# A change to a kernel

A Trainium2 kernel in raw Bass. Each change is traced through the code before it is run; then its result is given, and at the end why.

## The inputs

From the reference program:

~~~python
D_MODEL = 1024
BATCH = 1
SEQ = 512
DEPTH = 2
N_META = 16
BLOCK_Q = 128
MIX_WIDTH = D_MODEL // 2
V_HEAD_DIM = 64
MLA_HEADS = MIX_WIDTH // V_HEAD_DIM
QK_NOPE_DIM = 64
QK_ROPE_DIM = 32
QK_HEAD_DIM = QK_NOPE_DIM + QK_ROPE_DIM
Q_LORA_RANK = 3 * D_MODEL // 8
KV_LORA_RANK = D_MODEL // 4
ROPE_BASE = 10000.0
CONV_WIDTH = MIX_WIDTH
CONV_K = 3
S5_WIDTH = MIX_WIDTH
S5_GROUP = 16
S5_GROUPS = S5_WIDTH // S5_GROUP
S5_STATE = 64
N_BRANCH = 3
D_FF = 128 * ((8 * D_MODEL // 3 + 127) // 128)
ALPHA = (2.0 * DEPTH) ** 0.25
BETA = (8.0 * DEPTH) ** -0.25
LN_EPS = 1e-5
RMS_EPS = 1e-6
IN_SPLITS = (Q_LORA_RANK, KV_LORA_RANK, QK_ROPE_DIM, CONV_WIDTH, CONV_WIDTH, CONV_WIDTH, S5_WIDTH, N_BRANCH * D_MODEL)
D_IN = sum(IN_SPLITS)
kernel_name = "hybrid_mla_shortconv_s5_deepnorm_macaron"
~~~

The reference program's inputs, by name, type and shape:

~~~text
x: float32 [1, 512, 1024]
meta: float32 [16, 1024]
ffn1_w_gate: float32 [2, 1024, 2816]
ffn1_w_up: float32 [2, 1024, 2816]
ffn1_w_down: float32 [2, 2816, 1024]
ln1_g: float32 [2, 1024]
ln1_b: float32 [2, 1024]
w_in: float32 [2, 1024, 5792]
mla_q_norm_g: float32 [2, 384]
mla_w_uq: float32 [2, 384, 768]
mla_kv_norm_g: float32 [2, 256]
mla_w_ukv: float32 [2, 256, 1024]
mla_w_o: float32 [2, 512, 1024]
conv_w: float32 [2, 3, 512]
conv_b: float32 [2, 512]
conv_w_out: float32 [2, 512, 1024]
s5_a_re: float32 [2, 32, 64]
s5_a_im: float32 [2, 32, 64]
s5_log_dt: float32 [2, 32]
s5_b_re: float32 [2, 32, 64, 16]
s5_b_im: float32 [2, 32, 64, 16]
s5_c_re: float32 [2, 32, 16, 64]
s5_c_im: float32 [2, 32, 16, 64]
s5_d: float32 [2, 32, 16]
s5_w_glu: float32 [2, 512, 512]
s5_b_glu: float32 [2, 512]
s5_w_out: float32 [2, 512, 1024]
w_o: float32 [2, 1024, 1024]
ln2_g: float32 [2, 1024]
ln2_b: float32 [2, 1024]
ffn2_w_gate: float32 [2, 1024, 2816]
ffn2_w_up: float32 [2, 1024, 2816]
ffn2_w_down: float32 [2, 2816, 1024]
ln3_g: float32 [2, 1024]
ln3_b: float32 [2, 1024]
~~~

## The kernel

This version passes the check below. Parts that the changes do not touch are left out, as marked.

~~~python
import numpy as np
import concourse.bass as bass
from concourse import mybir
from contextlib import ExitStack
P = 128
D_MODEL, SEQ, DEPTH, N_META = 1024, 512, 2, 16
L = SEQ + N_META
HALF = L // 2
TB = 3
SUM_AT = 272
MIX = D_MODEL // 2
HEADS, NOPE, ROPE, VDIM = 8, 64, 32, 64
# ... lines 13 to 19 left out
KD, NF, MT = D_MODEL // P, D_FF // P, MIX // P
# ... lines 21 to 24 left out
KT = [(i * P, min(P, L - i * P)) for i in range((L + P - 1) // P)]
NQ = len(KT)
EDGE = KT[-1][1]
QT = [(0, EDGE)] + [(EDGE + i * P, P) for i in range(NQ - 1)]
EDGE_AT = 400
VREG = (NQ - 1) * P
PV_AT = [0, 352, L]
# ... lines 32 to 43 left out
PARTS = [(0, 6), (6, 8), (14, 8)]
PART_AT = [sum(2 * nf + KD for _, nf in PARTS[:n]) for n in range(len(PARTS))]
FFN_CH = 2 * NF + len(PARTS) * KD
WHOLE = KD // 2
FFN_TAKES = (len(PARTS) - 1) * KD + WHOLE
TAKES = 2 * FFN_TAKES + WHOLE
HALF_BANK = [(0, 2, 1, 3), (0, 2, 0, 2)]
# ... lines 51 to 159 left out
def build(nc, t):
# ... lines 161 to 164 left out
    with ctx:
# ... lines 166 to 214 left out
        small, _ = new("softmax_cols", [P, 4, 2 * NQ])
# ... lines 216 to 221 left out
        glf = at("hid_rest", [P, 8, L], f32, U(8))
        z = at("ln_in", [P, KD, L], f32, U(16))
        cl = at("s5_out", [P, TC, 2, 512], f32, cl_at)
        lfS = at("s5_in_states", [P, 2, PAIRS, GROUP, TC], f32, end(2 * PAIRS * GROUP * TC))
        bcomp = at("s5_b_own", [P, 2, PAIRS * GROUP], f32, U(43))
        lfT = at("s5_in", [P, 2, PAIRS, P], f32, lfT_at)
        turns = [at(n, [P, PAIRS, NC], f32, U(k)) for n, k in (("s5_turns_re", 24), ("s5_turns_im", 26))]
        ug = at("s5_u", [P, TC, MT, NC], f32, U(0))
        X = at("s5_state", [P, 2, PAIRS, NC], f32, U(4))
        u8 = at("s5_u_stacked", [P, 8, MT, NC], f32, U(8))
        zh = at("conv_hi", [P, MT, L], f32r, U(8))
        zl = at("conv_lo", [P, MT, L], f32r, U(12))
        zlf = at("conv_rest", [P, MT, L], f32, U(12))
        cql = at("cq_lo", [P, 3, L], f32r, U(16))
        cqf = at("cq_raw", [P, 3, L], f32, U(16))
        kvl = at("ckv_lo", [P, 2 * L + P], f32r, U(19))
        kvf = at("ckv_raw", [P, 2, L], f32, U(19))
        kvo = U(19) + (2 * L + P) * 4
        decays = at("s5_decays", [P, PAIRS, NC], f32, kvo)
        kvh = at("ckv_hi", [P, 2 * L + P], f32r, kvo)
        cqh = at("cq_hi", [P, 3, L], f32r, U(24))
        back = [at(f"s5_back{n}", [P, 2, HALF], f32, U(k)) for n, k in enumerate((11, 15))]
        K = at("s5_toeplitz", [P, MT, TC, P], f32, lfT_at)
        yh = at("s5_y_hi", [P, MT, L], f32r, U(41))
        yl = at("s5_y_lo", [P, MT, L], f32r, U(45))
        mh = at("mix_hi", [P, KD, L], f32r, U(36))
        ml = at("mix_lo", [P, KD, L], f32r, U(0))
        mlf = at("mix_rest", [P, KD, L], f32, U(0))
        sh = at("s5_hi", [P, MT, L], f32r, U(8))
        oh = at("att_hi", [P, MT, L], f32r, U(12))
        sl = at("s5_lo", [P, MT, L], f32r, U(28))
        slf = at("s5_rest", [P, MT, L], f32, U(28))
        ol = at("att_lo", [P, MT, L], f32r, U(32))
        olf = at("att_rest", [P, MT, L], f32, U(32))
        V = at("v", [P, NQ, HEADS * VDIM], f32, U(36))
        PT = at("probs_T", [P, NQ, L], f32, U(41))
        pr = at("probs", [P, 2, L], f32, U(46))
        qT = at("q", [P, 2, L], f32, U(48))
        kT = at("k", [P, 2, L], f32, U(50))
        vb = at("v_head", [P, 2, NQ, VDIM], f32, stat_off + 3 * UNIT)
        conv_u = at("conv_u", [P, L + 2], f32, stat_off + UNIT)
        s5p = at("s5_params", [P, 12, PAIRS], f32, stat_off)
        tmp = at("s5_tmp", [P, 4, 512], f32, stat_off)
        turned_hi = at("turned_hi", [P, 4, KD // 2, HALF], f32r, U(24))
        turned_lo = at("turned_lo", [P, 4, KD // 2, HALF], f32r, U(32))
        turned_raw = at("turned_raw", [P, 4, KD // 2, HALF], f32, U(32))
        w_pair = at("w_pair", [P, 2, 2, 8 * P], f32, U(40))
        w_sum = at("w_sum", [P, 4, HALF_SLOT], f32, U(48))
        kept = at("crossed_first", [P, HALF], f32, stat_off)
        part_sum = [at(f"crossed_sum{n}", [P, HALF], f32, stat_off + o) for n, o in enumerate((UNIT // 2, 2 * UNIT))]
        beside = [kr[:, 0:HALF_SLOT], *(stat[:, k, 0:HALF_SLOT] for k in (3, 4))]
        def sums_of(g):
            return [w_sum[:, 0], *(beside if g % 2 else (w_sum[:, k] for k in range(1, 4)))]
        def copy_bank(g, k):
            return ps[:, 4 * (g % 2) + (1, 3, 2)[k], 0:HALF_SLOT]
        def copied_at(l, n, k):
            return (l * len(BESIDE) + BESIDE.index(n)) * 3 + (k + 1)
        def form_of(l, c):
            g, k = IS_FORM[c]
            g += l * N_CROSS
            wp, (s1, s2, s3, s4) = w_pair[:, g % 2], sums_of(g)
            return (s1, wp[:, 0, 0:HALF_SLOT], s2, s3, wp[:, 0, HALF_SLOT:8 * P], wp[:, 1, HALF_SLOT:8 * P], s4)[k]
        ghf, yhf, ohf, shf, mhf = (v.bitcast(f32) for v in (gh, yh, oh, sh, mh))
        kvh3, kvl3 = (v[:, 0:2 * L].rearrange("p (k t) -> p k t", k=2) for v in (kvh, kvl))
        ps = ctx.enter_context(nc.psum_tensor("ps", [P, 8, 512], f32))
        apart = lambda k, sp=EVERY: ps[:, 2 * k:2 * k + 2, 0:sp.half]
        def pair(k, sp=EVERY):
            if sp.one_bank:
                return ps[:, 2 * k, :].rearrange("p (h t) -> p h t", h=2)
            return apart(k, sp)
        two = lambda ap: ap.rearrange("p (h t) -> p h t", h=2)
        HALVES = [slice(0, HALF), slice(HALF, L)]
        def own_pair(i, b):
            return 2 + i % 2
        def beside_pair(i, b):
            return 3 - i % 2
        def q_pair(i, b):
            return 3 if (i, b) == (0, 0) else own_pair(i, 0) if b else own_pair(i - 1, 1)
        def k_pair(i):
            return 1 if i == 0 else beside_pair(i - 1, 1)
        def o_bank(i, b, part):
            return 2 * (own_pair(i, b) if b else beside_pair(i, b)) + part
        def edge(b, j):
            bank, c0 = (1, EDGE_AT) if j == NQ - 1 else (2 + (NQ * b + j) % 2, j * P)
            return ps[0:EDGE, bank, c0:c0 + min(QT[j][1], 32)]
        def sem(name):
            return ctx.enter_context(nc.semaphore(name))
        w_loaded = [sem(f"w_loaded{s}") for s in range(RAW)]
        w_rounded, w_split, chunk_done = sem("w_rounded"), sem("w_split"), sem("chunk_done")
        const_in, out_written = sem("const_in"), sem("out_written")
        x_ready = [sem("x_ready_a"), sem("x_ready_b")]
        z_half = [sem("z_half_a"), sem("z_half_b")]
        half_done, ln_dev, ln_root = sem("half_done"), sem("ln_dev"), sem("ln_root")
        ln_out = [sem("ln_out_a"), sem("ln_out_b")]
        pair_in = [sem(f"pair_in{k}") for k in range(KD // 2)]
        rest_in = [sem(f"rest_in{k}") for k in range(2)]
        par_in, s5p_in, b_in, c_in = sem("par_in"), sem("s5p_in"), sem("b_in"), sem("c_in")
        dve_step, passed = sem("dve_step"), sem("passed")
        silu_done, hid_done = sem("silu_done"), sem("hid_done")
        z_taken, ln_sums, ln_stat = sem("z_taken"), sem("ln_sums"), sem("ln_stat")
        ln_square = sem("ln_square")
        ln_mean, ln_var, ln_scaled, ln_hi = sem("ln_mean"), sem("ln_var"), sem("ln_scaled"), sem("ln_hi")
        ln_wide = sem("ln_wide")
        dt_done, trig_in, trig_done, s5_half = sem("dt_done"), sem("trig_in"), sem("trig_done"), sem("s5_half")
        m1_taken, lf_ready, lf_turned, lf_taken, cl_ready, f_ready = (
            sem("m1_taken"), sem("lf_ready"), sem("lf_turned"), sem("lf_taken"), sem("cl_ready"), sem("f_ready"))
        kr_taken = sem("kr_taken")
        u_stacked, rms_taken = sem("u_stacked"), sem("rms_taken")
        f_taken, scan_done, conv_taken, conv_hi, conv_done = (sem("f_taken"), sem("scan_done"), sem("conv_taken"),
                                                              sem("conv_hi_done"), sem("conv_done"))
        rms_sums, rms_stat, rms_sd, rms_scaled, rms_hi, lat_ready = (
            sem("rms_sums"), sem("rms_stat"), sem("rms_sd"), sem("rms_scaled"), sem("rms_hi"),
            sem("lat_ready"))
        k_zero, k_ready, k_taken, y_ready, y_taken, gelu_done, yh_done, y_split = (
            sem("k_zero"), sem("k_ready"), sem("k_taken"), sem("y_ready"), sem("y_taken"), sem("gelu_done"),
            sem("yh_done"), sem("y_split"))
        glu_sig, glu_out = sem("glu_sig"), sem("glu_out")
        kr_done, kr_set, v_done, v_taken = sem("kr_done"), sem("kr_set"), sem("v_done"), sem("v_taken")
        q_copied, k_copied, q_ready, vb_done = (sem("q_copied"), sem("k_copied"),
                                                          sem("q_ready"), sem("vb_done"))
        k_beside = sem("k_beside")
        w_swapped, conv_sig, conv_mul = sem("w_swapped"), sem("conv_sig"), sem("conv_mul")
        s_split, o_split = sem("s_split"), sem("o_split")
        s_done, nb_ready, p_exp, p_ready, t_done, pt_done, pv_done, o_done = (
            sem("s_done"), sem("nb_ready"), sem("p_exp"), sem("p_ready"), sem("t_done"), sem("pt_done"),
            sem("pv_done"), sem("o_done"))
        gate_sig, merge_mul, mix_rest, mix_hi_done, mix_done = (sem("gate_sig"), sem("merge_mul"), sem("mix_rest_done"),
                                                                sem("mix_hi_done"), sem("mix_done"))
        pair_loaded = [sem(f"w_pair_loaded{n}") for n in range(2)]
        sum_made, first_kept, crossed_step = sem("w_sum_made"), sem("crossed_first_kept"), sem("crossed_step")
        hid_made, hid_rounded, block_copied = sem("hid_made"), sem("hid_rounded"), sem("block_copied")
        turned_made, turned_hi_done, turned_ready = sem("turned_made"), sem("turned_hi_done"), sem("turned_ready")
        ones_set, first_hi, table_set = sem("ones_set"), sem("first_hi"), sem("table_set")
        block = ctx.enter_context(nc.Block())
        def wait_apart(eng, s, value):
            eng.wait_ge(s, value)
            eng.sem_inc(passed, 1)
        def loop(eng, start, end):
            eng.sem_inc(passed, 1)
            return eng.Fori(start, end)
        def takes_at(l, which, part):
            return l * TAKES + (0, FFN_TAKES, FFN_TAKES + WHOLE)[which] + part * KD
        def done_at(l, c):
            return l * CH + (c + 1 + SLOTS)
        @block.sync
        def _(sp):
            def load(l, c, it_chunks, ncols, src, k):
                wait_apart(sp, w_split, it_chunks + raw_free(l, c))
                dst = w_raw[:, raw_of(c), 0:ncols].rearrange("p (k m) -> p k m", k=k)
                sp.dma_start(dst, src).then_inc(w_loaded[raw_of(c)], 16)
            def rows(w, l, r0, nk, c0, nm):
                return w[ds(l, 1), r0:r0 + nk * P, ds(c0, nm)].rearrange("a (k p) m -> p (a k) m", p=P)
            def load_q(l, c, it_chunks, h):
                wait_apart(sp, w_split, it_chunks + raw_free(l, c))
                dst = w_raw[:, raw_of(c), 0:3 * P].rearrange("p (k m) -> p k m", k=3)
                uq, rot = t["mla_w_uq"], ROPE // 2
                sp.dma_start(dst[:, :, 0:QKD], rows(uq, l, 0, 3, h * QKD, QKD)).then_inc(w_loaded[raw_of(c)], 16)
                for n in range(2):
                    sp.dma_start(dst[:, :, QKD + n * rot:QKD + (n + 1) * rot],
                                 rows(uq, l, 0, 3, h * QKD + (NOPE + (1 - n) * rot), rot)).then_inc(w_swapped, 16)
            def load_k(l, c, it_chunks, h):
                wait_apart(sp, w_split, it_chunks + raw_free(l, c))
                dst = w_raw[:, raw_of(c), 0:2 * P].rearrange("p (k m) -> p k m", k=2)
                for n, done in enumerate((w_loaded[raw_of(c)], k_beside)):
                    sp.dma_start(dst[:, :, n * NOPE:(n + 1) * NOPE],
                                 rows(t["mla_w_ukv"], l, 0, 2, (h + n) * P, NOPE)).then_inc(done, 16)
            def load_kr(l, c):
# ... lines 389 to 433 left out
            for l in range(DEPTH):
                ffn(l, B_FFN1, t["ffn1_w_gate"], t["ffn1_w_up"], t["ffn1_w_down"])
                w_in = t["w_in"]
                for n, c0 in enumerate([C_U + P * k for k in range(MT)] + [P * k for k in range(5)]):
                    load(l, B_M1 + n, 0, 8 * P, rows(w_in, l, 0, KD, c0, P), KD)
                load_kr(l, B_M1 + N_M1 - 1)
                for m in range(MT):
                    for n, c0 in enumerate((C_XBAR, C_C, C_B)):
                        load(l, B_CONV + 3 * m + n, 0, 8 * P, rows(w_in, l, 0, KD, c0 + P * m, P), KD)
# ... lines 443 to 478 left out
        def _(pool):
# ... lines 480 to 497 left out
            def norm(l, which, c0):
                root(l, which, 0)
                if l * 3 + which < 3 * DEPTH - 1:
                    for n in range(SLOTS):
                        split(l, c0 + n)
# ... lines 503 to 529 left out
        def _(pe):
# ... lines 531 to 542 left out
            def product(out, c, k0, hi, lo, n_tiles, first, last, m=P, at=0, split=None, halves=(0, 1), behind=(),
                        sp=EVERY):
                for n, (w, x) in enumerate(((w_hi, hi), (w_hi, lo), (w_lo, hi))):
# ... lines 546 to 549 left out
                    for k in range(n_tiles):
                        wk = held(w, c, (at + k) * m, (at + k + 1) * m)
                        for dst, tokens in columns(out[0:m], sp, halves):
                            ins = nc.tensor.matmul(dst, wk, x[:, k0 + k, tokens],
                                                   start=first and k == 0 and n == 0,
                                                   stop=last and k == n_tiles - 1 and n == 2)
                return ins
            def by_tiles(l, outs, c, hi, lo, ready, n0, nk=KD, halves=(0, 1), free=(), at_tile=None, then=None,
                         sp=EVERY, rests_last=False):
                for k in range(nk):
                    if k == at_tile:
                        then()
                    for j, out in enumerate(outs):
# ... lines 563 to 566 left out
                        if j == 0:
                            pe.wait_ge(ready, n0 + (k + 1))
# ... lines 569 to 606 left out
            def layer_norm_sums(n, h):
                pe.wait_ge(ln_sums, n * 3 + (h + 3))
                sp = norm_span(n)
                for src, bank in ((stat[:, 1], 4 + h), (stat[:, 2], 6 + h)):
                    for j in range(sp.blocks):
                        t0 = sp.halves[h].start + j * sp.tok
                        ins = nc.tensor.matmul(ps[0:sp.tok, bank, SUM_AT + j:SUM_AT + j + 1], src[:, t0:t0 + sp.tok],
                                               ones[:, 0:1], start=True, stop=True)
                    ins.then_inc(ln_stat, 1)
            def spread(n, h, src, bank):
                sp = norm_span(n)
                for j in range(sp.blocks):
                    ins = nc.tensor.transpose(ps[:, bank, j * sp.tok:(j + 1) * sp.tok],
# ... lines 620 to 628 left out
            def last_tiles(l, which, c, hi, lo, nk):
# ... lines 630 to 632 left out
                for h in range(2):
                    for d in range(WHOLE, KD):
# ... lines 635 to 639 left out
                        bank = HALF_BANK[h][d - WHOLE]
                        for p, (w, x) in enumerate(((w_hi, hi), (w_hi, lo), (w_lo, hi))):
# ... lines 642 to 645 left out
                            for k in range(nk):
                                ins = nc.tensor.matmul(ps[:, bank, 0:sp.half], held(w, c + d, k * P, (k + 1) * P),
# ... lines 648 to 654 left out
            def crossed(l, unit, banks, free):
# ... lines 656 to 660 left out
                def form(n, bank, xs, start):
                    rounded(l, c + n)
                    for i, (w, x) in enumerate(((w_hi, xs[0]), (w_hi, xs[1]), (w_lo, xs[0]))):
                        if i == 2:
                            split_ready(l, c + n)
                        for k in range(KD // 2):
                            ins = nc.tensor.matmul(ps[:, banks + bank, 0:sp.half], held(w, c + n, k * P, (k + 1) * P), x[:, k],
# ... lines 668 to 713 left out
            def gate_up(l, bu, n0, t0, part, nf):
                if part:
                    pe.wait_ge(z_taken, t0 + 1)
                with loop(pe, 1 if part == 0 else 0, nf // 2) as i:
                    for j in range(2):
                        c = bu + 2 * j
                        rounded(l, c, i * 4)
                        pe.wait_ge(silu_done, n0 + i * 2 + (j + 1))
# ... lines 722 to 724 left out
                        pe.wait_ge(hid_done, n0 + i * 2 + (j + 1))
                        product(pair(2 * j + 1), c + 1, 0, xh, xl, KD, True, True, split=(l, c + 1, i * 4)).then_inc(chunk_done, 1)
            def ffn(l, b0, w):
                x0 = l * 24 + w * 16
                sp = stream(l) if w else EVERY
                for part, ((f0, nf), at_) in enumerate(zip(PARTS, PART_AT)):
                    bu, bd = b0 + at_, b0 + (DOWN_AT[part] if w else at_ + 2 * nf)
                    n0 = (l * 2 + w) * NF + f0
                    t0 = takes_at(l, 2 * w, part)
                    if part == 0:
                        pe.wait_ge(silu_done, n0 + 2)
                        pe.wait_ge(hid_done, n0 + 2)
                        first_products(l, bu, x0, l * 3 + (1 if w else -1))
                    if w:
                        for q in range(1 if part == 0 else 0, nf // 2):
                            crossed_group(l, part, q, n0 + 2 * q, t0)
                    else:
                        gate_up(l, bu, n0, t0, part, nf)
                    pe.wait_ge(silu_done, n0 + (nf + 1))
                    def down(d, at_loop, hid, shift=False):
                        c = bd + d
                        pe.wait_ge(z_taken, t0 + at_loop + (d + 1))
                        if hid:
                            split_ready(l, c, at_loop)
                            pe.wait_ge(hid_done, n0 + nf)
                            product(pair(d % 2, sp), c, 0, gh, gl, nf - 2, True, False, sp=sp)
                            pe.wait_ge(hid_done, n0 + (nf + 1))
# ... lines 752 to 754 left out
                            pe.wait_ge(hid_done, n0 + (nf + 2))
# ... lines 756 to 767 left out
                    else:
                        pe.wait_ge(silu_done, n0 + (nf + 2))
# ... lines 770 to 844 left out
            def s5_outputs(l):
# ... lines 846 to 848 left out
                for m in range(MT):
# ... lines 850 to 852 left out
                    for j in range(TC):
                        for bank, (lo, up) in enumerate(((0, 4), (4, 8))):
# ... lines 855 to 857 left out
                            nc.tensor.matmul(ps[:, a + bank, (s0 - lo) * NC:4 * NC], K[:, m, j, :],
# ... lines 859 to 869 left out
            def glu(l):
                by_tiles(l, [pair(MT - 1 - m) for m in range(MT - 1)], B_GLU, yh, yl, y_split, l * MT, nk=MT,
                         free=[(v_taken, l * NQ + 2), (v_taken, l * NQ + 4)])
                c = B_GLU + MT - 1
                rounded(l, c)
                pe.wait_ge(v_taken, l * NQ + NQ)
                product(pair(0), c, 0, yh, yl, MT, True, True, split=(l, c)).then_inc(chunk_done, 1)
            def values(l):
# ... lines 878 to 880 left out
                for k in range(2):
                    c = B_V + k
                    split_ready(l, c)
                    for i in range(NQ):
# ... lines 885 to 892 left out
                pe.wait_ge(v_done, l * NQ + NQ)
                pe.sem_inc(chunk_done, 1)
            def heads(l):
# ... lines 896 to 918 left out
                    if part == 0:
                        split_ready(l, c, i * 8)
                        pe.wait_ge(o_done, l * HEADS + i * 2 + b)
                    return product(pair(beside_pair(i, b), stream(l)), c, 2 * part, zh, zl, 2, part == 0, part == 1, at=2 * part,
                                   sp=stream(l))
                def scores(h0, b, j):
                    q0, nq = QT[j]
                    if j == 0:
                        pe.wait_ge(q_ready, h0 + (b + 1))
                        pe.wait_ge(q_copied, h0 + (b + 1))
                        pe.wait_ge(k_copied, h0 + (b + 1))
                    if j < NQ - 1:
                        ins = nc.tensor.matmul(ps[0:nq, j % 2, 0:q0 + nq], qT[:, b, q0:q0 + nq],
                                               kT[:, b, 0:q0 + nq], start=True, stop=True)
                    else:
                        for h in range(2):
                            ins = nc.tensor.matmul(ps[0:nq, h, 0:HALF], qT[:, b, q0:q0 + nq],
                                                   kT[:, b, h * HALF:(h + 1) * HALF], start=True, stop=True)
                    ins.then_inc(s_done, 1)
                def transposes(h0, b, j):
                    q0, nq = QT[j]
                    buf = (NQ * b + j) % 2
                    wait_apart(pe, p_ready, (h0 + b) * NQ + (j + 1))
                    wait_apart(pe, pt_done, (h0 + b) * NQ + (j + 1))
                    for k in range(j):
                        nc.tensor.transpose(ps[:, 2 + buf, k * P:(k + 1) * P], pr[:, buf, k * P:(k + 1) * P], ident[:])
                    r = slice(max(nq - 32, 0), nq)
                    nc.tensor.transpose(edge(b, j), pr[r, buf, j * P:j * P + EDGE], ident[r, r]).then_inc(t_done, 1)
                def values_ready(h0, b, tiles, last):
                    wait_apart(pe, pt_done, (h0 + b) * NQ + (tiles + 2))
                    wait_apart(pe, vb_done, h0 + (b + 1))
                    if b == 0:
                        pe.wait_ge(conv_mul, h0 + 1)
                    elif last:
                        pe.wait_ge(conv_sig, h0 + (b + 1))
                    else:
                        pe.wait_ge(q_copied, h0 + (b + 2))
                        pe.wait_ge(q_ready, h0 + (b + 2))
                both = [(k, part) for k in range(NQ) for part in range(2) if KT[k][0] < PV_AT[part + 1]]
                def values_sum(i, h0, b, blocks):
                    for k, part in blocks:
                        k0, nk = KT[k]
                        first, end = PV_AT[part:part + 2]
                        q0 = max(k0, first)
                        stop = k == NQ - 1 or KT[k + 1][0] >= end
                        ins = nc.tensor.matmul(
                            ps[64 * part:64 * part + 64, o_bank(i, b, part), q0 - first:end - first],
                            vb[0:nk, b, k, :], PT[0:nk, k, q0:end],
                            start=k == 0, stop=stop, skip_group_check=True)
                        if stop:
                            ins.then_inc(pv_done, 1)
                def head(i, b, i_next, last=False, first=False):
                    h0, n0, n = l * HEADS + i * 2, l * HEADS + i_next * 2, 1 - b
                    if first:
                        gate(i, b, 1)
                    else:
                        gate(i, b, 0)
                    transposes(h0, b, 0)
                    scores(h0, b, 2)
                    transposes(h0, b, 1)
                    scores(h0, b, 3)
                    if not first:
                        gate(i, b, 1)
                        transposes(h0, b, 2)
                    branch(i, b, 0)
                    if first:
                        transposes(h0, b, 2)
                    transposes(h0, b, 3)
                    scores(h0, b, 4)
                    branch(i, b, 1).then_inc(chunk_done, 1)
                    if last:
                        values_ready(h0, b, NQ - 1, last)
                        values_sum(i, h0, b, [at_ for at_ in both if at_[1] == 0])
                        transposes(h0, b, 4)
                        values_ready(h0, b, NQ, last)
                        values_sum(i, h0, b, [at_ for at_ in both if at_[1] == 1])
                        return
                    make_q(i_next, n)
                    transposes(h0, b, 4)
                    if n == 0:
# ... lines 999 to 1011 stand in the diff
                make_k(0)
                gate(0, 0, 0, k_there=False)
                pe.wait_ge(glu_sig, l * MT + MT)
                pe.wait_ge(kr_set, l + 1)
                scores(l * HEADS, 0, 0)
                scores(l * HEADS, 0, 1)
                pe.wait_ge(k_copied, l * HEADS + 2)
                head(0, 0, 0, first=True)
                head(0, 1, 1)
                for i in range(1, HEADS // 2 - 1):
                    head(i, 0, i)
                    head(i, 1, i + 1)
                head(HEADS // 2 - 1, 0, HEADS // 2 - 1)
                head(HEADS // 2 - 1, 1, 0, last=True)
            def merge(l):
                with loop(pe, 0, KD // 2) as i:
                    for b in range(2):
                        for r, (yhi, ylo) in enumerate(((sh, sl), (oh, ol))):
                            n = 2 * b + r
                            c = B_MERGE + 2 * n
                            rounded(l, c, i * 8)
                            pe.wait_ge(gate_sig, l * 2 * KD + i * 4 + (n + 1))
                            if n == 1:
                                pe.wait_ge(o_done, l * HEADS + HEADS)
                                pe.wait_ge(conv_mul, l * HEADS + HEADS)
                            product(pair(2 * (n % 2), stream(l)), c, 0, xh, xl, KD, True, True, split=(l, c, i * 8),
                                    sp=stream(l)).then_inc(chunk_done, 1)
                            rounded(l, c + 1, i * 8)
                            pe.wait_ge(merge_mul, l * 2 * KD + i * 4 + (n + 1))
                            if b == 0:
                                pe.wait_ge((s_split, o_split)[r], l * MT + MT)
                            product(pair(2 * (n % 2) + 1, stream(l)), c + 1, 0, yhi, ylo, MT, True, True, split=(l, c + 1, i * 8),
                                    sp=stream(l)).then_inc(chunk_done, 1)
            def w_o(l):
                pe.wait_ge(merge_mul, l * 2 * KD + (2 * KD + 1))
                by_tiles(l, [pair(0, stream(l)), pair(1, stream(l))], B_WO, mh, ml, mix_done, l * KD, sp=stream(l))
                layer_norm_first(l, 1)
                for d in range(2, WHOLE):
                    c = B_WO + d
                    rounded(l, c)
                    pe.wait_ge(z_taken, takes_at(l, 1, 0) + (d + 1))
                    product(pair(d % 2, stream(l)), c, 0, mh, ml, KD, True, True, split=(l, c), sp=stream(l)).then_inc(chunk_done, 1)
                last_tiles(l, 1, B_WO, mh, ml, KD)
            pe.wait_ge(ones_set, 1)
            for n in range(WARM):
                nc.tensor.matmul(ps[:, 7, 0:P], ones[:], ones[:], start=True, stop=True)
            for l in range(DEPTH):
                ffn(l, B_FFN1, 0)
                m1(l)
                conv(l)
                s5_outputs(l)
                values(l)
                glu(l)
                heads(l)
                merge(l)
                w_o(l)
                ffn(l, B_FFN2, 1)
            layer_norm_sums(3 * DEPTH - 1, 1)
            spread_mean(3 * DEPTH - 1, 1)
            spread_root(3 * DEPTH - 1, 1)
        @block.scalar
        def _(act):
            def ACTV(out, in_, f=ACT.Copy, **kw):
                return nc.scalar.activation(out, in_, f, **kw)
            def round_ahead(l, c, per4=0, i=None, times=1):
                c += AHEAD
                if l == DEPTH - 1 and c >= CH:
                    return
                if isinstance(i, int):
                    c, i = c + i * per4 * SLOTS, None
                n = max(COLS[c % CH], COLS[(c + (times - 1) * per4 * SLOTS) % CH])
                if c >= CH:
                    l, c = l + 1, c - CH
                assert FREE_AFTER[l * CH + c] == l * CH + c - SLOTS
                v, free = (l * len(REGULAR) + ORDER[c]) // RAW + 1, l * CH + (c + 1)
                if i is not None:
                    v, free = v + i * (per4 * SLOTS // RAW), free + i * (per4 * SLOTS)
                act.wait_ge(chunk_done, free)
                act.wait_ge(w_loaded[raw_of(c)], v * 16)
                ACTV(held(w_hi, c, 0, n), w_raw[:, raw_of(c), 0:n]).then_inc(w_rounded, 1)
# ... lines 1092 to 1311 left out
            act.sem_inc(pt_done, 2)
# ... lines 1313 to 1327 left out
            for l in range(DEPTH):
# ... lines 1329 to 1377 left out
                for k in range(NQ):
                    act.wait_ge(v_done, l * NQ + (k + 1))
# ... lines 1380 to 1404 left out
                def exps(i, b, j):
                    n, buf = (l * HEADS + i * 2 + b) * NQ + (j + 1), (NQ * b + j) % 2
# ... lines 1407 to 1409 left out
                    col = NQ * b + j
                    src, dst = (ps[0:nq, j % 2, 0:q0 + nq], pr[0:nq, buf, 0:q0 + nq]) if j < NQ - 1 else (
# ... lines 1412 to 1414 left out
                def copy_t(i, b, j):
                    n, bank = (l * HEADS + i * 2 + b) * NQ + (j + 3), 2 + (NQ * b + j) % 2
                    q0, nq = QT[j]
                    act.wait_ge(t_done, n)
                    if j:
                        ACTV(PT[:, 0:j, q0:q0 + P], ps[:, bank, 0:j * P].rearrange("p (k q) -> p k q", q=P))
                    w = min(nq, 32)
                    ACTV(PT[0:EDGE, j, j * P:j * P + EDGE], edge(b, j)[:, w - EDGE:w]).then_inc(pt_done, 1)
# ... lines 1423 to 1429 left out
                def head(i, b, i_next, swapped=None, first=False):
# ... lines 1431 to 1440 left out
                    if first:
                        act.wait_ge(glu_out, l * MT + MT)
                        act.wait_ge(v_taken, l * NQ + NQ)
# ... lines 1444 to 1485 left out
        def _(dve):
# ... lines 1487 to 1604 left out
            def ffn(l, b0, w, st):
                sp = stream(l) if w else EVERY
                for part, ((f0, nf), at_) in enumerate(zip(PARTS, PART_AT)):
                    bu, bd = b0 + at_, b0 + at_ + 2 * nf
                    t0 = takes_at(l, 2 * w, part)
                    for f in range(nf):
                        n0 = (l * 2 + w) * NF + f0 + f
                        dve.wait_ge(silu_done, n0 + 3)
# ... lines 1613 to 1628 left out
            def ffn_crossed(l, b0, st):
# ... lines 1630 to 1661 left out
                def combine(at_, steps=range(5)):
                    c, g, what = b0 + UNIT_AT[at_], l * N_CROSS + UNITS.index(at_), at_[2]
                    bank = lambda k: ps[:, 4 * what + k, 0:sp.half]
                    own, u2, u3 = (v[:, 0:sp.half] for v in (kept, *part_sum))
                    dve.wait_ge(first_kept, g + 1)
                    for k in steps:
                        out, a, b, form = ((u2, own, bank(3), 2), (u3, u2, bank(2), 3), (bank(3), u3, bank(1), 3),
                                           (bank(2), u2, bank(2), 5), (bank(1), u2, bank(1), 6))[k]
                        dve.wait_ge(chunk_done, done_at(l, c + form))
                        follow(tt(out, a, b, ADD), crossed_step, 5 * g + (k + 1))
                def make_hidden(part, f):
                    n0 = PARTS[part][0] + f
                    for j in range(2):
                        dve.wait_ge(silu_done, (l * 2 + 1) * NF + n0 + (j + 3))
                        up = apart(2 + j, sp)
                        stt(up, up, (1.0, -1.0)[j], two(glf[:, f + j, sp.all]), MUL, MUL).then_inc(hid_made, 1)
                def rest_hidden(part, f):
                    n0 = PARTS[part][0] - PARTS[0][1] + f
                    for j in range(2):
                        dve.wait_ge(hid_rounded, l * (NF - PARTS[0][1]) + n0 + (j + 1))
# ... lines 1682 to 1863 left out
            def conv_tile(l, m, st):
                n0 = 3 * m
                def there(n):
                    return conv_there(l, n0 + n)
                def taken(ins, n):
                    follow(ins, conv_taken, l * 3 * MT + (n0 + n + 1))
# ... lines 1870 to 1968 left out
            def heads(l, st):
# ... lines 1970 to 1975 left out
                def row_max(i, b, j):
                    q0, nq = QT[j]
                    col = NQ * b + j
                    dve.wait_ge(s_done, at_head(i, b) * NQ + (j + 1))
                    if j < NQ - 1:
# ... lines 1981 to 1987 left out
                def normalise(i, b, j):
                    q0, nq = QT[j]
                    col, buf = NQ * b + j, (NQ * b + j) % 2
                    dve.wait_ge(p_exp, at_head(i, b) * NQ + (j + 1))
# ... lines 1992 to 2001 left out
                def head(i, b, i_next, last=False, first=False):
# ... lines 2003 to 2017 left out
                    if not last:
# ... lines 2019 to 2022 left out
                for k in range(NQ - 1):
# ... lines 2024 to 2028 left out
                head(HEADS // 2 - 1, 1, 0, last=True)
# ... lines 2030 to 2157 left out
~~~

## The check

Each version is built for the chip and then run in the instruction-level simulator with its race detector on. The run must end, and the outputs must be finite and agree with the reference within bounds. A version can fail by a data race, a semaphore race, a deadlock, NaN or inf, wrong values, a read of memory that it has not written, or a refusal by the build. The simulator fills memory that was never written with NaN and refuses most reads of bytes that still belong to an earlier tile. The race detector takes semaphore waits and drains, with what follows from them, as order. Queue order serves between TensorE's matmuls and transposes, except in the row-tile case below; on another engine it does not order a compute instruction's write after an earlier compute instruction's read, whatever the distance. It also counts as data races, when nothing orders them, two engines on one PSUM bank and 32-partition quadrant, reads included; two matmuls from different row tiles of one tiling mode into one bank and quadrant; and two Pool instructions in which different Q7 cores both read or both write the same 16 partitions, the cores being counted from each operand's start partition. A wait on an engine's compute instruction covers its earlier compute instructions. Most reads of SBUF or PSUM bytes last written under another tensor's name are refused, padding included.

## Change 1, to the kernel above

~~~diff
--- before.py
+++ after.py
@@ -999,13 +999,13 @@
                         make_k(i_next)
                         values_ready(h0, b, NQ, last)
                         values_sum(i, h0, b, both)
+                        scores(n0, n, 0)
+                        scores(n0, n, 1)
                     else:
-                        values_ready(h0, b, NQ - 1, last)
-                        values_sum(i, h0, b, both[:1])
-                        wait_apart(pe, pt_done, (h0 + b) * NQ + (NQ + 2))
-                        values_sum(i, h0, b, both[1:])
-                    scores(n0, n, 0)
-                    scores(n0, n, 1)
+                        scores(n0, n, 0)
+                        scores(n0, n, 1)
+                        values_ready(h0, b, NQ, last)
+                        values_sum(i, h0, b, both)
                 pe.wait_ge(glu_sig, l * MT + 1)
                 make_q(0, 0)
                 pe.wait_ge(glu_sig, l * MT + 3)
~~~

### Trace

1. One hunk, in `head` on TensorE, in the part reached when `last` is false.
 - Branch `n == 0` (b = 1): the two `scores` calls move inside it and stay after `values_sum`, so nothing changes.
 - Branch `n == 1` (b = 0): `scores(n0, 1, 0)` and `scores(n0, 1, 1)` now precede the values. The two-piece wait becomes one `values_ready(h0, b, NQ, last)` followed by `values_sum(..., both)`.
 - Touched: PSUM banks 0 and 1, the o banks, `pt_done`, `vb_done`, `conv_mul`, `pv_done`, `s_done`, `q_ready`, `q_copied`, `k_copied`.

2. Shapes. L = 528, so NQ = 5, EDGE = 16 and QT = (0,16), (16,128), (144,128), (272,128), (400,128). `scores` j = 0 writes bank 0, partitions 0:16, columns 0:16. j = 1 writes bank 1, partitions 0:128, columns 0:144. j = 4 writes columns 0:264 of both banks.

3. Do the early scores overwrite j = 4 scores still being read? `transposes(h0, b, 4)` precedes them and waits `p_ready` >= (h0+b)*5+5. `normalise` waits on `p_exp`, and the exponential reads the scores after their maximum. That closes the reads of banks 0 and 1 by `row_max` and `exps`.

4. Are the values still complete? With tiles = 5, `values_ready` waits `pt_done` >= (h0+b)*5+7. `act.sem_inc(pt_done, 2)` gives the offset, and each `copy_t` adds 1, so that value means the j = 4 copy is done. For b = 0 it also waits `vb_done` and `conv_mul` >= h0+1. The old first piece ran `both[:1]` after value +6, and the new form waits for more. PT and vb reads are covered.

5. Could the next head overwrite `pr` or PT too early? `exps(i, 1, 1)` uses buffer (5+1)%2 = 0, which `transposes(h0, 0, 4)` reads. Its scores are issued after that transpose, and a wait on a TensorE instruction covers earlier ones. The next `copy_t` waits on a `t_done` from transposes placed after `values_sum`. Both close.

6. Who else uses banks 0 and 1 at this moment? `edge(b, j)` returns `(1, EDGE_AT)` for j = NQ-1. `transposes(h0, b, 4)` therefore writes its last block into bank 1, partitions 0:16, columns 400:432, then raises `t_done`. ScalarE's `copy_t(i, b, 4)` waits for that and runs `ACTV(PT[0:EDGE, j, ...], edge(b, j)[...]).then_inc(pt_done, 1)`, reading bank 1, quadrant 0.

7. What ordered that read before the next write of bank 1? In the old b = 0 branch it was `wait_apart(pe, pt_done, (h0 + b) * NQ + (NQ + 2))`, ahead of both scores. First trip, l = 0, i = 0, b = 0: `pt_done` >= 7, which is the fifth copy. In the b = 1 branch `values_ready(..., NQ, ...)` still stands ahead, needing 12 for head 1. In the new b = 0 branch that wait comes after the scores.

8. Does an earlier `pt_done` wait cover it? `transposes(0, 0, 4)` waits `pt_done` >= 5, which is 2 + 3 copies, so j = 0..2 only. It cannot wait for its own copy. Not covered.

9. Do the waits in `scores` cover it? For j = 0 these are `q_ready`, `q_copied` and `k_copied`, each >= 2 at head 1. The `k_copied` value was already waited for before `head(0, 0, ...)`. The two q counts follow `make_q(i_next, n)`, issued before `transposes(h0, b, 4)`, so nothing in their TensorE producer requires the edge copy. They would order it only if ScalarE placed its q copy after `copy_t(4)`; that order is in the omitted lines. The b = 1 `values_ready` waits for `pt_done` and `q_copied` separately, which gives no sign that one implies the other.

10. Middle trip, i = 1, b = 0, h0 = 2: `transposes` waits 10+5 = 15, the edge copy raises `pt_done` to 17, and `scores(2, 1, 1)` writes bank 1 without requiring 17. The last pair, i = 3, has the same form in its b = 0 head. The final b = 1 head returns earlier and is unaffected.

11. Are disjoint columns enough? Columns 0:144 and 400:432 differ, but the Trainium skill's PSUM page says TensorE writing and ScalarE reading one bank and quadrant together collide even at disjoint columns. The check counts this as a data race.

12. Could the earlier scores deadlock? They need q copies of a product already issued. No printed line makes those copies wait for this head's `pv_done`; a cycle has no visible support.

13. The strongest finding is the bank 1, quadrant 0 conflict between `scores(n0, 1, 1)` and the ScalarE edge copy, first met in head 0 of layer 0. An unseen ScalarE order with q copied last would remove it, which leaves some doubt. The forecast is a data race.

Verdict before the run: it fails with a data race (chance of passing: 20 in 100).

### Result

The version failed with a data race.

~~~text
PsumBankConflict: PSUM bank conflict (core 0): PE WRITE(ps) and the earlier Activation READ(ps) both use PSUM bank 1, partitions 0-31, and nothing orders them: the earlier instruction is Activation instruction #265 and engine PE is only synchronized with Activation instructions through #263.
Prior Instruction I-20982 : ACT Activation out=[dt.float32@probs_T_113_set+2624:[[2640, 16], [1, 16]]] in=[dt.float32@ps_set+928:[[4096, 16], [1, 16]], 0, 1, 0] func=ActivationFunctionType.Copy  update:S[pt_done]++1
Current Instruction I-6932 :  PE Matmult out=[dt.float32@ps_set+512:[[4096, 128], [1, 144]]] in=[dt.float32@k_116_set+528:[[1056, 128], [1, 144]], dt.float32@q_115_set+544:[[1056, 128], [1, 128]]] start_tensor_calc=True stop_tensor_calc=True tile_size=(128, 128) tile_position=(0, 0)  update:S[s_done]++1
~~~

## Trying a fix

Steps 6 to 9 found this. The PE write at `ps` offset 512, width 144, is `scores(n0, n, 1)`; Activation #265 reads offset 928, bank 1 column 416, in `copy_t` j = 4. PE knows ScalarE through #263. The repair orders that copy before the bank 1 scores.

~~~diff
--- before.py
+++ after.py
@@ -1004,4 +1004,5 @@
                     else:
                         scores(n0, n, 0)
+                        wait_apart(pe, pt_done, (h0 + b) * NQ + (NQ + 2))
                         scores(n0, n, 1)
                         values_ready(h0, b, NQ, last)
~~~

At head 0 the wait asks for 7, the initial 2 plus five copies, so the edge read ends before bank 1 is written. `scores(n0, n, 0)` touches only bank 0 and stays early, and both scores still precede the values. The copy needs only transposes already issued, so no cycle appears. The remaining risk is a left-out wait on `s_done` that relied on the values coming before the scores. Chance of passing: 77 in 100.

The patched version passed the check.

The run confirms that one wait for the corner copy, ahead of `scores(n0, n, 1)`, is enough for the simulator; it was not run on a chip. It cures the fault: both scores still precede the values. Given up is the overlap of the bank 1 scores with that copy. The same wait before `scores(n0, n, 0)` would also serve but hold the bank 0 scores. The feared left-out dependence on `s_done` did not show.

## Why change 1 failed

The deciding rule, in the Trainium skill's PSUM page and in the check, is that two engines may not use one bank and quadrant unordered, even at disjoint columns. Before the change, the b = 0 branch waited for the corner copy between the two pieces of the values, ahead of both scores. By that page a chip is harmed when the two accesses overlap: `PSUM_COLLISION` and wrong data read. Not run there.

The trace in hindsight. The forecast was right. Steps 6 to 9 decided it and hold: the corner lives in bank 1, the wait that covered its copy moved behind the scores, and the earlier wait in `transposes` stops short of it. Step 3 leaned partly on left-out lines for the maximum and exponential. Step 9 left open whether ScalarE's q copy might come after the corner copy; the message settles that the waits in `scores` gave no cover in the reported case. Step 12's deadlock doubt is settled by the patched version, which keeps the early scores and ends.

To carry over. When matmuls are moved ahead of a semaphore wait, list every tile that shares their PSUM bank and quadrant, small corners at other columns included, and check that a remaining wait covers each other engine's last read or write of it.
